# A change to a kernel

A Trainium2 kernel in raw Bass. Each change is traced through the code before it is run; then its result is given, and at the end why.

## The inputs

From the reference program:

~~~python
D_MODEL = 1024
BATCH = 1
SEQ = 512
DEPTH = 2
N_MEM = 256
N_HEADS = 4
HEAD_DIM = 64
BRANCH_W = N_HEADS * HEAD_DIM
N_BRANCH = 5
ROPE_THETA = 500000.0
ROT_64 = 16
ROT_32 = 8
Q_BLOCK = 128
IDX_HEADS = 8
IDX_DIM = 32
TOPK_MAX = 256
MOBA_BLOCK = 256
MOBA_TOPK = 3
MOBA_Q_CHUNK = 64
DIFF_DIM = 32
Q_LORA = 256
KV_LORA = 128
MLA_NOPE = 64
MLA_ROPE = 32
MLA_V = 64
DN_ALPHA = (2 * DEPTH) ** 0.25
DN_BETA = (8 * DEPTH) ** -0.25
LN_EPS = 1e-5
RMS_EPS = 1e-6
IN_LAYOUT = (
    ("a_q", BRANCH_W), ("a_k", BRANCH_W), ("a_v", BRANCH_W),
    ("i_q", IDX_HEADS * IDX_DIM), ("i_k", IDX_DIM), ("i_w", IDX_HEADS),
    ("b_q", BRANCH_W), ("b_k", BRANCH_W), ("b_v", BRANCH_W),
    ("c_q", BRANCH_W), ("c_k", BRANCH_W), ("c_v", BRANCH_W),
    ("d_cq", Q_LORA), ("d_ckv", KV_LORA), ("d_kr", MLA_ROPE),
    ("e_q", BRANCH_W),
    ("z", N_BRANCH * BRANCH_W),
    ("g", N_BRANCH * D_MODEL),
)
IN_WIDTH = sum(s for _, s in IN_LAYOUT)
def setup_inputs(seed: int = 0) -> dict:
    key = jax.random.key(seed)
    ks = jax.random.split(key, 16)
    f32 = jnp.float32
    def nrm(k, shape, scale):
        return jax.random.normal(k, shape, f32) * scale
    return {
        "x": nrm(ks[0], (BATCH, SEQ, D_MODEL), 1.0),
        "mem": nrm(ks[1], (BATCH, N_MEM, D_MODEL), 1.0),
        "ln0_g": 1.0 + nrm(ks[2], (D_MODEL,), 0.02),
        "ln0_b": nrm(ks[3], (D_MODEL,), 0.02),
        "w_in": nrm(ks[4], (DEPTH, D_MODEL, IN_WIDTH), D_MODEL ** -0.5),
        "mla_q_norm": 1.0 + nrm(ks[5], (DEPTH, Q_LORA), 0.02),
        "w_uq": nrm(ks[6], (DEPTH, Q_LORA, N_HEADS * (MLA_NOPE + MLA_ROPE)), Q_LORA ** -0.5),
        "mla_kv_norm": 1.0 + nrm(ks[7], (DEPTH, KV_LORA), 0.02),
        "w_ukv": nrm(ks[8], (DEPTH, KV_LORA, N_HEADS * (MLA_NOPE + MLA_V)), KV_LORA ** -0.5),
        "diff_lam": nrm(ks[9], (DEPTH, 4, DIFF_DIM), 0.1),
        "diff_norm": 1.0 + nrm(ks[10], (DEPTH, 2 * DIFF_DIM), 0.02),
        "w_mem_kv": nrm(ks[11], (DEPTH, D_MODEL, 2 * BRANCH_W), D_MODEL ** -0.5),
        "w_branch": nrm(ks[12], (DEPTH, N_BRANCH, BRANCH_W, D_MODEL), BRANCH_W ** -0.5 * DN_BETA),
        "w_out": nrm(ks[13], (DEPTH, D_MODEL, D_MODEL), D_MODEL ** -0.5 * DN_BETA),
        "ln_g": 1.0 + nrm(ks[14], (DEPTH, D_MODEL), 0.02),
        "ln_b": nrm(ks[15], (DEPTH, D_MODEL), 0.02),
    }
def setup_inputs(seed=0):
    import zlib
    import numpy as np
    out = dict(_drawn_inputs(seed))
    spreads = {}
    factors = {'mem': 7.104,
     'ln0_g': 2.775,
     'ln0_b': 2.668,
     'mla_q_norm': 8.0,
     'w_uq': 5.112,
     'mla_kv_norm': 8.0,
     'w_ukv': 3.924,
     'diff_lam': 8.0,
     'diff_norm': 8.0,
     'w_mem_kv': 6.735}
    for name, (base, spread) in spreads.items():
        noise = np.random.default_rng([zlib.crc32(name.encode()), seed]).standard_normal(out[name].shape)
        drawn = base * np.exp(spread * noise) if base else spread * noise
        out[name] = __import__('jax').numpy.asarray(drawn.astype(out[name].dtype))
    for name, factor in factors.items():
        out[name] = (out[name] * factor).astype(out[name].dtype)
    return out
~~~

## The kernel

This version passes the check below. Parts that the changes do not touch are left out, as marked.

~~~python
from contextlib import ExitStack
import numpy as np
import concourse.bass as bass
from concourse import mybir
F32 = mybir.dt.float32
F32R = mybir.dt.float32r
ALU = mybir.AluOpType
ACT = mybir.ActivationFunctionType
AX = mybir.AxisListType
P = 128
D = 1024
T = 512
DEPTH = 2
NT = T // P
KD = D // P
MEM = 256
NH = 4
HD = 64
BW = NH * HD
N_BRANCH = 5
IH, ID = 8, 32
TOPK = min(256, T // 4)
ROUNDS = TOPK // 8
QL, KVL = 256, 128
MR = 32
ROPE_THETA = 500000.0
ALPHA = (2 * DEPTH) ** 0.25
LN_EPS = 1e-5
RMS_EPS = 1e-6
MASKED = -1.0e30
TAKEN = -3.0e38
NAMES = [("a_q", BW), ("a_k", BW), ("a_v", BW), ("i_q", IH * ID), ("i_k", ID), ("i_w", IH),
         ("b_q", BW), ("b_k", BW), ("b_v", BW), ("c_q", BW), ("c_k", BW), ("c_v", BW),
         ("d_cq", QL), ("d_ckv", KVL), ("d_kr", MR), ("e_q", BW), ("z", N_BRANCH * BW), ("g", N_BRANCH * D)]
OFF = {}
# ... lines 36 to 39 left out
IN_WIDTH = _at
BRANCH = {b: i for i, b in enumerate("ABCDE")}
SCALE = {"A": HD ** -0.5, "B": HD ** -0.5, "C": (HD // 2) ** -0.5, "D": (HD + MR) ** -0.5, "E": HD ** -0.5}
UNITS = NT * NH
CHUNKS = {
# ... lines 45 to 54 left out
WIDTH = {c: sum(w for _, w in r) for c, r in CHUNKS.items()}
WIDTH["O0"] = WIDTH["O1"] = 512
ORDER = ["IX", "E", "A1", "A0", "B1", "B0", "gE0", "gE1", "gB0", "gB1", "C0", "C1", "D0", "D1",
         "gA0", "gA1", "gC0", "gC1", "gD0", "gD1", "O0", "O1"]
LAG_T, LAG_V = 2, 3
def att_steps(b):
    out = []
    for i in range(UNITS + LAG_V):
        out.append([("V", b, i - LAG_V)] if i >= LAG_V else [])
        if 0 <= i - LAG_T < UNITS:
            out[-1].append(("T", b, i - LAG_T))
        out.append([("S", b, i)] if i < UNITS else [])
    return out
def diff_steps():
    out = []
    for i in range(UNITS + 5):
        first, second, third = [], [], []
        if i < UNITS:
            first.append(("S", "C", 2 * i))
            second.append(("S", "C", 2 * i + 1))
        if 0 <= i - 1 < UNITS:
            second.insert(0, ("W", i - 1))
            third.append(("T", "C", i - 1))
        if 0 <= i - 2 < UNITS:
            third.insert(0, ("V", "C", i - 2))
        out += [first, second, third]
    return [x for x in out if x]
PLACES = [
    ("top of tile 1", ("A1", 0, 0, 1), ("A0", 0, 2, 1), 0.0),
    ("index scores", ("E", 0, 2, 0), ("A0", 0, 2, 1), 0.0),
    ("index transposes", ("IX", 1, 3, 0), ("E", 0, 2, 1), 0.0),
    ("top of tile 2", ("A0", 1, 1, 0), ("B1", 1, 3, 1), 0.0),
    ("E queries", ("E", 1, 2, 1), ("A1", 0, 0, 1), 0.0),
    ("E attention", ("A1", 0, 0, 0), ("A0", 1, 2, 1), 0.0),
    ("A queries and keys", ("A0", 1, 3, 1), ("B1", 0, 1, 0), 0.0),
    ("top of tile 3", ("B0", 1, 0, 1), ("gE1", 1, 1, 1), 0.0),
    ("E out", ("B1", 0, 1, 1), ("B1", 1, 2, 1), 0.0),
    ("B out", ("gE1", 1, 1, 1), ("gB0", 0, 2, 0), 0.0),
    ("B queries and keys", ("B0", 1, 2, 1), ("gE0", 0, 1, 0), 0.0),
    ("B attention", ("gE0", 0, 0, 0), ("gE1", 1, 1, 0), -0.05),
    ("A out", ("gB1", 1, 3, 1), ("C0", 1, 1, 0), 0.0),
    ("A attention", ("gB0", 0, 1, 1), ("gB1", 1, 1, 1), 0.0),
    ("norm gains", ("gB0", 1, 3, 0), ("gB0", 1, 3, 0), 0.0),
    ("C queries and keys", ("C1", 0, 3, 0), ("C1", 1, 1, 1), 0.0),
    ("C attention", ("C1", 1, 0, 0), ("gA1", 0, 3, 1), 0.0),
    ("lambda", ("gB1", 1, 3, 1), ("C1", 0, 1, 0), 0.0),
    ("roots and C norms", ("gA1", 1, 0, 0), ("gA1", 1, 3, 0), 0.0),
    ("D heads", ("gA1", 1, 0, 0), ("gA1", 1, 3, 1), 0.0),
    ("D norms", ("D0", 1, 1, 0), ("D1", 0, 2, 1), 0.0),
    ("D latents", ("D1", 0, 2, 1), ("D1", 1, 2, 1), 0.0),
    ("C out", ("gC0", 0, 0, 0), ("gC0", 0, 3, 1), 0.0),
    ("D attention", ("gC0", 0, 2, 0), ("gD0", 0, 1, 1), -0.1),
    ("D out", ("gD0", 0, 0, 1), ("gD0", 1, 0, 0), 0.0),
]
def plan():
    groups = [(c, kh, t, part) for c in ORDER for kh in range(2) for t in range(NT) for part in range(2)]
    at = {g: i for i, g in enumerate(groups)}
    extra = [[] for _ in groups]
    def spread(steps, first, last, bend=0.0):
        a, b = at[first], at[last]
        for i, s in enumerate(steps):
            x = i / len(steps)
            extra[a + int((b - a + 1) * ((1 - bend) * x + bend * x * x) + 1e-6)].extend(s)
    halves = [(c, kh) for c in ORDER for kh in range(2)]
    for i in range(1, len(halves)):
        c, kh = halves[i - 1]
        extra[at[(c, kh, 0, 0)]].append(("split",) + halves[i] + (0,))
        extra[at[(c, kh, 1, 0)]].append(("split",) + halves[i] + (1,))
        if c[0] == "g" and kh == 0:
            extra[at[(c, 0, 1, 0)]].append(("splitb", c))
    start = [("split", ORDER[0], 0, 0), ("split", ORDER[0], 0, 1), ("mkv", 0), ("xj", 0, 0), ("xj", 0, 1), ("mkv", 1), ("xj", 1, 0), ("xj", 1, 1)]
    extra[at[(ORDER[0], 0, 0, 1)]] += [("xj", 2, 0), ("xj", 2, 1)]
    extra[at[(ORDER[0], 0, 1, 1)]] += [("xj", 3, 0), ("xj", 3, 1)]
    def tiles(*kind):
        return [[kind + (t,)] for t in range(NT)]
    idx = [[("I", t, h)] for t in range(1, NT) for h in range(IH)]
    tops = [[[(kind, t, r)] for r in range(ROUNDS) for kind in ("top", "take")] for t in range(NT)]
    steps_of = {
        "index transposes": tiles("ixj"), "index scores": idx, "top of tile 1": tops[1],
        "top of tile 2": tops[2], "top of tile 3": tops[3] + [[("KB",)]],
        "E queries": tiles("ej"), "E attention": att_steps("E"), "E out": tiles("yj", "E"),
        "A queries and keys": tiles("qk", "A"), "A attention": att_steps("A"), "A out": tiles("yj", "A"),
        "B queries and keys": tiles("qk", "B"), "B attention": att_steps("B"), "B out": tiles("yj", "B"),
        "C queries and keys": tiles("qk", "C"), "C attention": diff_steps(), "C out": tiles("yj", "C"),
        "D norms": tiles("rms"), "roots and C norms": [[("R",)]] + tiles("F"), "D latents": tiles("cj"),
        "D heads": [[("du", 0)], [("du", 1)], [("dj", 0)], [("du", 2)], [("dj", 1)], [("du", 3)], [("dj", 2)], [("dj", 3)]],
        "D attention": att_steps("D"), "D out": tiles("yj", "D"),
        "norm gains": [[("prm",)]], "lambda": [[("lam",)]],
    }
    for name, first, last, bend in PLACES:
        spread(steps_of[name], first, last, bend)
    extra[at[("gD1", 1, 2, 0)]] += [("mj", 0, 0), ("mj", 0, 1)]
    extra[at[("gD1", 1, 3, 0)]] += [("mj", 1, 0), ("mj", 1, 1)]
    extra[at[("O0", 0, 0, 1)]] += [("mj", 2, 0), ("mj", 2, 1)]
    extra[at[("O0", 0, 1, 1)]] += [("mj", 3, 0), ("mj", 3, 1)]
    extra[at[("O1", 1, 1, 1)]] += [("l1", 0)]
    extra[at[("O1", 1, 2, 1)]] += [("l1", 1), ("l2", 0)]
    extra[at[("O1", 1, 3, 1)]] += [("l1", 2), ("l2", 1), ("l1", 3), ("l2", 2), ("l2", 3)]
    steps = list(start)
    for g, more in zip(groups, extra):
        steps.append(("grp",) + g)
        steps += more
    return steps
PLAN = plan()
SPLITS = [(c, kh) for c in ORDER for kh in range(2)]
def loads():
    out = []
    for c in ORDER:
        if c == "gB1":
            out.append(("prm", 0))
        out.append((c, 0))
        out.append((c, 1))
        if c[0] == "g":
            out.append(("wb", c))
        if c == "gA1":
            out.append(("du", 0))
    return out
LOADS = loads()
NRAW, NW = 2, 2
assert len(LOADS) % NRAW == 0 and len(SPLITS) % NW == 0
C_ID, C_MASK = 0, P
C_ROPE = C_MASK + T
R64, R32, RM = 0, 32, 48
ROPE_W = 48 + 2 * MR
C_LAM = C_ROPE + NT * ROPE_W
C_EPS = C_LAM + 2 * DEPTH
C_RE = C_EPS + 2
C_N = C_RE + 1
def constants():
    c = np.zeros((P, C_N), np.float32)
    p = np.arange(P)
    c[:, C_MASK + T - P:C_MASK + T] = np.where(p[None, :] <= p[:, None], 0.0, MASKED)
    c[:, C_ID:C_ID + P] = np.eye(P)
    for t in range(NT):
        pos = (t * P + p).astype(np.float32)
        for off, rot in ((R64, 16), (R32, 8), (RM, MR)):
            inv = np.float32(ROPE_THETA) ** (-np.arange(0, rot, 2, dtype=np.float32) / np.float32(rot))
            ang = pos[:, None] * inv[None, :].astype(np.float32)
            co, si = np.cos(ang), np.sin(ang)
            at = C_ROPE + t * ROPE_W + off
            c[:, at:at + 2 * rot] = np.concatenate([co, co, -si, si], 1)
    for layer in range(DEPTH):
        init = 0.8 - 0.6 * float(np.exp(-0.3 * layer))
        c[:, C_LAM + layer] = -init
        c[:, C_LAM + DEPTH + layer] = (1.0 - init) * 0.5
    c[:, C_EPS] = LN_EPS
# ... lines 201 to 204 left out
    def __init__(self, sem, known):
        self.sem, self.n, self.base, self.known = sem, 0, 0, known
    def step(self, key, by=1):
        self.n += by
        self.known.setdefault(key, self.n - self.base if key[0] != "first" else self.n)
        return by
    def layer(self, layer):
        if layer == 1:
            self.known.setdefault("per_layer", self.n - self.base)
        if layer == 0:
            self.known["ahead"] = self.n
        self.base = self.n
    def at(self, layer, key):
        if key[0] == "first":
            return self.known.get(key, 1)
        return self.known.get("ahead", 0) + layer * self.known.get("per_layer", 0) + self.known.get(key, 1)
def build(nc, known, x, mem, ln0_g, ln0_b, w_in, mla_q_norm, w_uq, mla_kv_norm, w_ukv, diff_lam,
          diff_norm, w_mem_kv, w_branch, w_out, ln_g, ln_b, consts, out):
    with ExitStack() as ctx:
        def sb(name, shape, dt=F32):
            return ctx.enter_context(nc.sbuf_tensor(name, shape, dt))
        def tally(name):
            return Tally(ctx.enter_context(nc.semaphore(name)), known.setdefault(name, {}))
        X = sb("residual", [P, NT, D])
        XTH = sb("stationary_head", [P, KD, T], F32R)
        XTL = sb("stationary_rest", [P, KD, T], F32R)
        M = sb("merged", [P, NT, D])
        MK_RAW = M[:].rearrange("p t d -> p (t d)").rearrange("p (s k n) -> p s k n", s=2, k=4)
        RAW = sb("raw_weights", [P, NRAW, 4 * 512])
        WH = sb("weights_head", [P, NW, 4 * 512], F32R)
        WL = sb("weights_rest", [P, NW, 4 * 512], F32R)
        WBH = sb("branch_weights_head", [P, 2, 512], F32R)
        WBL = sb("branch_weights_rest", [P, 2, 512], F32R)
        ST = sb("staged_features", [P, NT, 512])
        VZ = sb("values_and_gates", [P, 2, NT, 512])
        KC = sb("mla_keys", [P, 2, NH, HD + MR])
        QK = sb("queries_keys_T", [P, 4, T])
        QK2 = sb("queries_keys_T2", [P, 4, T])
        YTH = sb("branch_out_T_head", [P, 2, T], F32R)
        YTL = sb("branch_out_T_rest", [P, 2, T], F32R)
        IX_STAGE = M[:, :, 0:(IH + 1) * 3 * ID].rearrange("p t (h r c) -> p t h r c", h=IH + 1, r=3)
        IX_Q = [None, YTH, YTL, WBH]
        IX_K = WBL[:, 0, :]
        SM = sb("probabilities", [P, 2, T])
        PT = sb("probabilities_T", [P, T])
        TH = sb("activated", [P, 2, 512])
        SC_W = [0, 0, 2 * P, 5 * P]
        SC = sb("index_scores", [P, 9 * P])
        IW = sb("index_weights", [P, NT, IH])
        LN_IN = VZ[:, 0, :, :].rearrange("p t n -> p (t n)")
        MEM_IN = VZ[:, 1, :, :].rearrange("p t n -> p (t n)").rearrange("p (t d) -> p t d", t=2)
        MEMT = sb("memory_T", [P, KD, MEM])
        MKT = sb("memory_keys_T", [P, 2, MEM])
        MV = sb("memory_values", [P, 2, BW])
        PRM_N = QL + KVL + HD + 4 * ID
        PRM = sb("layer_norms", [P, PRM_N])
        CN = sb("consts_sb", [P, C_N])
        JNK = KC[:].rearrange("p a h c -> p (a h c)")[:, 0:QL]
        DS = sb("vector_scratch", [P, 512])
        DF = sb("diff_out", [P, BW])
        MAPS = [SM[:, 0, :], SM[:, 1, :], SC[:, 0:T], SC[:, T:2 * T]]
        CF = sb("map_factors", [P, 4])
        NMX = sb("negated_maxima", [P, 4])
        RS = sb("row_sums", [P, 2, 8])
        RI = sb("reciprocals", [P, 8])
        DEV = sb("deviations", [P, NT])
        MS = sb("mla_norm_sums", [P, NT, 4])
        CS = sb("diff_norm_sums", [P, 2, NT, NH])
        BNS = sb("half_tile_stats", [P, NT, 12])
        BN = sb("norm_stats", [P, 16])
        LAM = sb("lambdas", [P, 8])
        DN = PRM[:, QL + KVL:QL + KVL + HD]
        TOP = sb("top_eight", [P, 8])
        G = [ctx.enter_context(nc.psum_tensor(f"product{i}", [P, 512], F32)) for i in range(NT)]
        U = ctx.enter_context(nc.psum_tensor("branch_product", [P, 512], F32))
        S = ctx.enter_context(nc.psum_tensor("scores", [P, 512], F32))
        TP = ctx.enter_context(nc.psum_tensor("transposed", [P, 512], F32))
        O = ctx.enter_context(nc.psum_tensor("context", [P, 512], F32))
# ... lines 283 to 290 left out
        stored = tally("stored")
        gemm = tally("product_done")
        u_done = tally("branch_product_done")
        s_done = tally("scores_done")
# ... lines 295 to 313 left out
        final = tally("branch_tile_ready")
        rest = tally("rest_of_stationary")
        summed = tally("squares_summed")
        residual = tally("residual_added")
# ... lines 318 to 322 left out
        def new_layer(mine, layer):
            for c in mine:
                c.layer(layer)
        ident = CN[:, C_ID:C_ID + P]
        def mask(w):
            return CN[:, C_MASK + T - w:C_MASK + T]
        def rope(t, off, half):
            at = C_ROPE + t * ROPE_W + off
            return CN[:, at:at + 2 * half], CN[:, at + 2 * half:at + 3 * half], CN[:, at + 3 * half:at + 4 * half]
        def raw_slot(item):
            return LOADS.index(item) % NRAW
        def w_slot(c, kh):
            return SPLITS.index((c, kh)) % NW
        def half_view(buf, slot, c):
            w = WIDTH[c]
            return buf[:, slot, 0:4 * w].rearrange("p (k n) -> p k n", k=4)
        def unit(b, u, maps=1):
            t, j = divmod(u, NH * maps)
            return t, j, MEM if b == "E" else (t + 1) * P
        def score_unit(b, u):
            return unit(b, u, 2 if b == "C" else 1)
        def probs(b, u):
            return MAPS[u % 4] if b == "C" else MAPS[u % 2]
        def vz(b):
            return 0 if b in "AC" else 1
        def before(key_step):
            same = [s for s in PLAN if s[0] == key_step[0]]
            i = same.index(key_step)
            return same[i - 1] if i else None
        block = ctx.enter_context(nc.Block())
        @block.sync
        def _(sp):
            def load_x(t):
                sp.dma_start(X[:, t, :], x[0, t * P:(t + 1) * P, :]).then_inc(x_in[t].sem, x_in[t].step(("first", t), 16))
            def load_mk(L, kh):
                sp.dma_start(MK_RAW[:, kh], w_mem_kv[L, kh * 512:(kh + 1) * 512, :].rearrange(
                    "(k p) n -> p k n", p=P)).then_inc(mk_in[kh].sem, mk_in[kh].step(("mk",), 16))
# ... lines 360 to 372 left out
            for L in range(DEPTH):
                new_layer([*raw, ln_in], L)
                for i, item in enumerate(LOADS):
# ... lines 376 to 380 left out
                    else:
                        old, Lo = None, 0
                    if old is None:
                        pass
                    elif old[0] == "du":
# ... lines 386 to 403 left out
                    elif item[0] == "prm":
                        at = 0
                        for src, w in ((mla_q_norm[L], QL), (mla_kv_norm[L], KVL), (diff_norm[L], HD),
                                       (diff_lam[L].rearrange("a b -> (a b)"), 4 * ID)):
                            key = item if at + w == PRM_N else ("part", "prm", at)
                            sp.dma_start(RAW[:, s, at:at + w], src.partition_broadcast(P)).then_inc(sem.sem, sem.step(key, 16))
                            at += w
# ... lines 411 to 414 left out
                    else:
                        c, kh = item
                        view = half_view(RAW, s, c)
                        at, ranges = 0, CHUNKS[c]
                        for j, (c0, w) in enumerate(ranges):
                            key = item if j == len(ranges) - 1 else ("part", c, kh)
                            sp.dma_start(view[:, :, at:at + w],
                                         w_in[L, kh * 512:(kh + 1) * 512, c0:c0 + w].rearrange("(k p) n -> p k n", p=P)).then_inc(sem.sem, sem.step(key, 16))
# ... lines 423 to 432 left out
                    sp.wait_ge(gained.sem, gained.at(DEPTH - 1, ("last",)))
# ... lines 434 to 436 left out
        def _(pool):
            def offset(L, t, key, b):
                pool.wait_ge(gained.sem, gained.at(L, key))
                nc.gpsimd.tensor_tensor(X[:, t, :], X[:, t, :], b, ALU.add).then_inc(normed.sem, normed.step(key))
            for t in range(NT - 1):
                offset(0, t, ("first", t), LN_IN[:, D:2 * D])
            for L in range(DEPTH):
                new_layer([lo_done, normed, prm_copied], L)
                for step in PLAN:
                    if step[0] == "l2" and step[1] < NT - 1:
                        offset(L, step[1], ("t", step[1]), LN_IN[:, D:2 * D])
                    if step[0] == "prm":
                        if L > 0:
                            pool.wait_ge(final.sem, final.at(L - 1, ("D", NT - 1)))
                        rw = raw[raw_slot(("prm", 0))]
                        pool.wait_ge(rw.sem, rw.at(L, ("prm", 0)))
                        nc.gpsimd.tensor_copy(PRM[:], RAW[:, raw_slot(("prm", 0)), 0:PRM_N]).then_inc(prm_copied.sem, prm_copied.step(("prm",)))
                    if step[0] == "split":
                        item, piece = step[1:3], step[3]
                        pool.wait_ge(head.sem, head.at(L, step))
                        sw, sr, n = w_slot(*item), raw_slot(item), 2 * WIDTH[item[0]]
                        half = slice(piece * n, (piece + 1) * n)
                        nc.gpsimd.tensor_tensor(WL[:, sw, half], RAW[:, sr, half], WH[:, sw, half].bitcast(F32),
                                                ALU.subtract).then_inc(lo_done.sem, lo_done.step(item if piece else step))
                    elif step[0] == "splitb":
                        item = ("wb", step[1])
                        pool.wait_ge(head.sem, head.at(L, item))
                        sr = raw_slot(item)
                        nc.gpsimd.tensor_tensor(WBL[:].rearrange("p k n -> p (k n)"), RAW[:, sr, 0:1024],
                                                WBH[:].rearrange("p k n -> p (k n)").bitcast(F32),
                                                ALU.subtract).then_inc(lo_done.sem, lo_done.step(item))
        @block.tensor
        def _(pe):
            freed = {}
            def claim(bank):
                if bank in freed:
                    c, L, key = freed.pop(bank)
                    pe.wait_ge(c.sem, c.at(L, key))
            def product3(dst, xh, xl, wh, wl, start, stop):
                nc.tensor.matmul(dst, xh, wh, start=start, stop=False)
                nc.tensor.matmul(dst, xh, wl, start=False, stop=False)
                return nc.tensor.matmul(dst, xl, wh, start=False, stop=stop)
            pe.wait_ge(ident_in.sem, ident_in.at(0, ("first", "i")))
            for t in range(2):
                pe.wait_ge(mem_in[t].sem, mem_in[t].at(0, ("first", "m")))
                for j in range(4):
                    for i in range(2):
                        last = nc.tensor.transpose(G[j][:, (2 * i + t) * P:(2 * i + t + 1) * P],
                                                   MEM_IN[:, t, (2 * j + i) * P:(2 * j + i + 1) * P], ident)
                    if t == 1:
                        last.then_inc(t_done.sem, t_done.step(("first", "mem", j)))
                        freed[f"G{j}"] = (moved, 0, ("first", j))
            for L in range(DEPTH):
                new_layer([gemm, u_done, s_done, t_done, v_done, m_done], L)
                for step in PLAN:
                    kind = step[0]
                    if kind == "grp":
                        _, c, kh, t, part = step
                        w = WIDTH[c]
                        if kh == 0 and part == 0:
                            claim(f"G{t}")
                        if c == ORDER[0] and kh == 0:
                            pe.wait_ge(rest.sem, rest.at(L, ("x", t, 1)))
                        if c[0] == "O" and kh == 0:
                            pe.wait_ge(rest.sem, rest.at(L, ("m", t, 1)))
                        if t == 0 and part == 0:
                            pe.wait_ge(lo_done.sem, lo_done.at(L, (c, kh)))
                        wh, wl = (half_view(b, w_slot(c, kh), c) for b in (WH, WL))
                        for k in range(2 * part, 2 * part + 2):
                            kk = 4 * kh + k
                            last = product3(G[t][:, 0:w], XTH[:, kk, t * P:(t + 1) * P], XTL[:, kk, t * P:(t + 1) * P],
                                            wh[:, k, :], wl[:, k, :], kk == 0, kk == KD - 1)
                        if part == 0:
                            continue
                        last.then_inc(gemm.sem, gemm.step((c, kh, t)))
                        if kh == 1:
                            if c in ("A0", "B0", "C0", "IX"):
                                freed[f"G{t}"] = (copied, L, (c, t))
                            elif c[0] == "g":
                                freed[f"G{t}"] = (act_out, L, (c, t))
                            elif c[0] == "O":
                                freed[f"G{t}"] = (residual, L, (c, t))
                            elif c == "D0":
                                freed[f"G{t}"] = (gated, L, (c, t))
                            else:
                                freed[f"G{t}"] = (used, L, (c, t))
                            if c[0] == "g":
                                claim("U")
                                if t == 0:
                                    pe.wait_ge(lo_done.sem, lo_done.at(L, ("wb", c)))
                                    pe.wait_ge(rest.sem, rest.at(L, ("y", c[1], NT - 1)))
                                for k in range(2):
                                    last = product3(U[:], YTH[:, k, t * P:(t + 1) * P], YTL[:, k, t * P:(t + 1) * P],
                                                    WBH[:, k, :], WBL[:, k, :], k == 0, k == 1)
                                last.then_inc(u_done.sem, u_done.step((c, t)))
                                freed["U"] = (used, L, (c, t))
                    elif kind == "mkv":
                        kh = step[1]
                        banks = [("G0", G[0]), ("G1", G[1]), ("U", U), ("S", S)]
                        if kh == 0:
                            for name, _ in banks:
                                claim(name)
                            if L == 0:
                                for j in range(4):
                                    pe.wait_ge(moved.sem, moved.at(0, ("first", j)))
                        pe.wait_ge(mk_in[kh].sem, mk_in[kh].at(L, ("mk",)))
                        for k in range(4):
                            kk = 4 * kh + k
                            for j in range(2):
                                nc.tensor.matmul(banks[j][1][:, 0:MEM], MK_RAW[:, kh, k, j * P:(j + 1) * P], MEMT[:, kk, :],
                                                 start=kk == 0, stop=kk == KD - 1)
                            for j in range(2):
                                last = nc.tensor.matmul(banks[2 + j][1][:, 0:BW], MEMT[:, kk, j * P:(j + 1) * P],
                                                        MK_RAW[:, kh, k, BW:2 * BW], start=kk == 0, stop=kk == KD - 1)
                        last.then_inc(m_done.sem, m_done.step(step))
                        for j, (name, _) in enumerate(banks):
                            freed[name] = (copied, L, ("mkv", j))
                    elif kind in ("xj", "mj"):
                        _, t, j = step
                        name, bank = ("TP", TP) if j == 0 else ("O", O)
                        claim(name)
                        if kind == "xj":
                            if L == 0 and t == NT - 1:
                                pe.wait_ge(gained.sem, gained.at(0, ("first", "last")))
                            elif L == 0:
                                pe.wait_ge(normed.sem, normed.at(0, ("first", t)))
                            elif t == NT - 1:
                                pe.wait_ge(gained.sem, gained.at(L - 1, ("last",)))
# ... lines 565 to 570 left out
                        for i in range(4):
                            k = 4 * j + i
                            last = nc.tensor.transpose(bank[:, i * P:(i + 1) * P], src[:, t, k * P:(k + 1) * P], ident)
                        last.then_inc(t_done.sem, t_done.step(step))
                        freed[name] = (rest, L, (kind[0], t, j))
                    elif kind == "yj":
                        _, b, t = step
                        claim("TP")
                        pe.wait_ge(final.sem, final.at(L, (b, t)))
                        for i in range(2):
                            last = nc.tensor.transpose(TP[:, i * P:(i + 1) * P], VZ[:, vz(b), t, BW + i * P:BW + (i + 1) * P], ident)
                        last.then_inc(t_done.sem, t_done.step(step))
                        freed["TP"] = (rest, L, ("y", b, t))
                    elif kind == "ixj":
                        t = step[1]
                        pe.wait_ge(roped.sem, roped.at(L, ("IX", t)))
                        for g, (name, bank) in enumerate((("TP", TP), ("S", S))):
                            if t == 0:
                                continue
                            claim(name)
                            for i in range(4):
                                last = nc.tensor.transpose(bank[0:3 * ID, i * P:(i + 1) * P],
                                                           IX_STAGE[:, t, 4 * g + i].rearrange("p r c -> p (r c)"), ident)
                            last.then_inc(t_done.sem, t_done.step(("ixq", t, g)))
                            freed[name] = (moved, L, ("ixq", t, g))
                        claim("U")
                        nc.tensor.transpose(U[0:3 * ID, 0:P], IX_STAGE[:, t, IH].rearrange("p r c -> p (r c)"),
                                            ident).then_inc(t_done.sem, t_done.step(step))
                        freed["U"] = (moved, L, step)
                    elif kind in ("ej", "qk", "cj", "dj"):
                        t = step[-1]
                        claim("TP")
                        if kind == "ej":
                            pe.wait_ge(copied.sem, copied.at(L, ("E", t)))
# ... lines 605 to 615 left out
                        for i in range(n):
                            last = nc.tensor.transpose(TP[0:w, i * P:(i + 1) * P], src[:, i * w:(i + 1) * w], ident)
                        last.then_inc(t_done.sem, t_done.step(step))
                        freed["TP"] = (moved, L, step)
                        if kind == "dj":
                            claim("S")
                            for i in range(n):
                                last = nc.tensor.transpose(S[0:w, i * P:(i + 1) * P], KC[:, t % 2, i, :], ident)
                            last.then_inc(t_done.sem, t_done.step(("dk", t)))
                            freed["S"] = (moved, L, ("dk", t))
                    elif kind == "du":
                        t = step[1]
                        claim("S")
                        claim("O")
                        if t == 0:
                            rw = raw[raw_slot(("du", 0))]
# ... lines 632 to 634 left out
                        for k in range(2):
                            nc.tensor.matmul(S[:, 0:384], QK2[:, k, t * P:(t + 1) * P], wv[:, k * 384:(k + 1) * 384],
                                             start=k == 0, stop=k == 1)
                        nc.tensor.matmul(O[:], QK2[:, 2, t * P:(t + 1) * P], wv[:, 768:1280],
                                         start=True, stop=True).then_inc(m_done.sem, m_done.step(step))
                        freed["S"] = (copied, L, ("dq", t))
                        freed["O"] = (copied, L, ("dk", t))
                    elif kind == "I":
                        _, t, h = step
                        claim("U")
                        if h == 0:
                            pe.wait_ge(moved.sem, moved.at(L, ("ixj", t)))
                        w = (t + 1) * P
                        nc.tensor.matmul(U[:, 0:w], IX_Q[t][0:3 * ID, h // 4, (h % 4) * P:(h % 4 + 1) * P], IX_K[0:3 * ID, 0:w],
                                         start=True, stop=True).then_inc(s_done.sem, s_done.step(step))
                        freed["U"] = (act_out, L, step)
                    elif kind == "S":
                        _, b, u = step
                        t, j, w = score_unit(b, u)
                        claim("S")
                        if j == 0:
                            need = {"E": ("ej", t), "D": ("dk", t)}.get(b, ("qk", b, t))
                            pe.wait_ge(moved.sem, moved.at(L, need))
                            if b == "E" and u == 0:
                                pe.wait_ge(copied.sem, copied.at(L, ("mkv", 3)))
                        q = slice(t * P, (t + 1) * P)
# ... lines 661 to 668 left out
                        else:
                            r = slice(64 * (j % 2), 64 * (j % 2) + 64)
                            qk = QK2 if b == "A" else QK
                            lhs, rhs, row = qk[r, j // 2, q], qk[r, 2 + j // 2, 0:w], r.start
                        nc.tensor.matmul(S[:, 0:w], lhs, rhs, start=True, stop=True,
                                         tile_position=(row, 0)).then_inc(s_done.sem, s_done.step(step))
                        freed["S"] = (masked, L, (b, u))
                    elif kind == "T":
                        _, b, u = step
                        t, j, w = unit(b, u)
                        claim("TP")
                        if b == "C":
                            pe.wait_ge(joined.sem, joined.at(L, ("W", u)))
# ... lines 682 to 684 left out
                        for i in range(w // P):
                            last = nc.tensor.transpose(TP[:, i * P:(i + 1) * P], src[:, i * P:(i + 1) * P], ident)
                        last.then_inc(t_done.sem, t_done.step(step))
                        freed["TP"] = (moved, L, step)
                    elif kind == "V":
                        _, b, u = step
                        t, j, w = unit(b, u)
                        if j == 0:
                            claim("O")
                            if b == "D":
                                pe.wait_ge(copied.sem, copied.at(L, ("dk", t)))
# ... lines 696 to 698 left out
                        for i in range(w // P):
                            v = MV[:, i, j * HD:(j + 1) * HD] if b == "E" else VZ[:, vz(b), i, j * HD:(j + 1) * HD]
                            last = nc.tensor.matmul(O[:, j * HD:(j + 1) * HD], PT[:, i * P:(i + 1) * P], v,
                                                    start=i == 0, stop=i == w // P - 1)
                        last.then_inc(v_done.sem, v_done.step((b, u)))
# ... lines 704 to 706 left out
        def _(act):
            th_n = [0]
            th_users = []
            def th_slot(L, key):
                n = th_n[0]
                if n >= 2:
                    Lo, ko = th_users[n - 2]
                    act.wait_ge(used.sem, used.at(Lo, ko))
                th_n[0] += 1
                th_users.append((L, key))
                return n % 2
            def copy(dst, src, scale=1.0):
                return nc.scalar.activation(dst, src, ACT.Copy, scale=scale)
            def chain(ins):
                ins.then_inc(a_chain.sem, a_chain.step(("n",)))
                act.wait_ge(a_chain.sem, a_chain.n)
            def normalize(L, t, key):
                act.wait_ge(summed.sem, summed.at(L, key + ("scale",)))
                nc.scalar.activation(X[:, t, :], X[:, t, :], ACT.Identity, bias=BN[:, 4 * t + 3:4 * t + 4],
                                     scale=BN[:, 4 * t + 2:4 * t + 3]).then_inc(scaled.sem, scaled.step(key))
# ... lines 727 to 735 left out
            for L in range(DEPTH):
                new_layer([head, act_out, copied, exped, moved, rooted, scaled, squared, a_chain], L)
                for step in PLAN:
                    kind = step[0]
                    if kind == "split":
# ... lines 741 to 744 left out
                        if i >= NW:
                            act.wait_ge(gemm.sem, gemm.at(L, SPLITS[i - NW] + (NT - 1,)))
                        elif L > 0:
                            act.wait_ge(gemm.sem, gemm.at(L - 1, SPLITS[len(SPLITS) - NW + i] + (NT - 1,)))
                        n = 2 * WIDTH[item[0]]
                        half = slice(piece * n, (piece + 1) * n)
                        copy(WH[:, i % NW, half], RAW[:, raw_slot(item), half]).then_inc(head.sem, head.step(step))
                    elif kind == "splitb":
                        item = ("wb", step[1])
# ... lines 754 to 769 left out
                    elif kind in ("xj", "mj"):
                        _, t, j = step
                        act.wait_ge(t_done.sem, t_done.at(L, step))
                        bank = TP if j == 0 else O
                        copy(XTH[:, 4 * j:4 * j + 4, t * P:(t + 1) * P], bank[:].rearrange("p (k n) -> p k n", k=4)).then_inc(moved.sem, moved.step(step))
                    elif kind == "yj":
                        _, b, t = step
# ... lines 777 to 832 left out
                    elif kind == "R":
# ... lines 834 to 837 left out
                        nc.scalar.activation(CS[:, 1], CS[:, 0], ACT.Sqrt, scale=1.0 / HD,
                                             bias=CN[:, C_RE:C_RE + 1]).then_inc(rooted.sem, rooted.step(("C",)))
                    elif kind == "grp":
                        _, c, kh, t, part = step
                        if kh == 0 or part == 0:
                            continue
                        if c in ("A0", "B0", "C0"):
                            act.wait_ge(gemm.sem, gemm.at(L, (c, 1, t)))
                            copy(ST[:, t, :], G[t][:]).then_inc(copied.sem, copied.step((c, t)))
                        elif c == "IX":
                            act.wait_ge(gemm.sem, gemm.at(L, (c, 1, t)))
                            copy(IW[:, t, :], G[t][:, 288:296], scale=(IH * ID) ** -0.5).then_inc(copied.sem, copied.step(("iw", t)))
                            copy(ST[:, t, 0:288], G[t][:, 0:288]).then_inc(copied.sem, copied.step((c, t)))
                        elif c in ("E", "A1", "B1", "C1", "D1"):
                            s = th_slot(L, (c, t))
                            act.wait_ge(gemm.sem, gemm.at(L, (c, 1, t)))
                            z0 = 0 if c == "D1" else BW
                            nc.scalar.activation(TH[:, s, 0:BW], G[t][:, z0:z0 + BW], ACT.Tanh, scale=0.5).then_inc(act_out.sem, act_out.step((c, t)))
                            if c != "D1":
                                copy(VZ[:, vz(c[0]), t, 0:BW], G[t][:, 0:BW]).then_inc(copied.sem, copied.step((c, t)))
                        elif c == "D0":
                            act.wait_ge(gemm.sem, gemm.at(L, (c, 1, t)))
                            copy(ST[:, t, 384:416], G[t][:, 384:416]).then_inc(copied.sem, copied.step((c, t)))
                            if t > 0:
# ... lines 862 to 865 left out
                        elif c[0] == "g":
                            s = th_slot(L, (c, t))
                            act.wait_ge(gemm.sem, gemm.at(L, (c, 1, t)))
                            nc.scalar.activation(TH[:, s, :], G[t][:], ACT.Tanh, scale=0.5).then_inc(act_out.sem, act_out.step((c, t)))
                        elif c == "O1":
# ... lines 871 to 874 left out
        def _(dve):
            th_n = [0]
            latest = []
            def note(tally, key):
                latest[:] = [tally, tally.n + 1]
                return tally.step(key)
            def settle():
                if latest:
                    dve.wait_ge(latest[0].sem, latest[1])
            def go(ins):
                ins.then_inc(v_chain.sem, v_chain.step(("n",)))
            def chain(ins):
                ins.then_inc(v_chain.sem, v_chain.step(("n",)))
                dve.wait_ge(v_chain.sem, v_chain.n)
            def rotate(xv, heads, half, t, off, ticks):
# ... lines 890 to 899 left out
                ins = nc.vector.tensor_tensor(xv[:, :, 0:2 * half], c, r, ALU.add)
                if ticks is None:
                    chain(ins)
                else:
                    ins.then_inc(roped.sem, note(roped, ticks))
            def half_stats(t, j):
                return nc.vector.bn_stats(BNS[:, t, 6 * j:6 * j + 6], X[:, t, j * 512:(j + 1) * 512])
            def stats(t, key):
                chain(half_stats(t, 1))
                nc.vector.bn_aggr(BN[:, 4 * t:4 * t + 2], BNS[:, t, :]).then_inc(summed.sem, note(summed, key))
            def scale(L, t, root_key, key):
                dve.wait_ge(rooted.sem, rooted.at(L, root_key))
                chain(nc.vector.reciprocal(BN[:, 4 * t + 2:4 * t + 3], DEV[:, t:t + 1]))
                nc.vector.scalar_tensor_tensor(out=BN[:, 4 * t + 3:4 * t + 4], in0=BN[:, 4 * t:4 * t + 1], scalar=-1.0,
                                               in1=BN[:, 4 * t + 2:4 * t + 3], op0=ALU.mult,
                                               op1=ALU.mult).then_inc(summed.sem, note(summed, key + ("scale",)))
            def gain(L, t, key, g):
                dve.wait_ge(scaled.sem, scaled.at(L, key))
                nc.vector.tensor_tensor(X[:, t, :], X[:, t, :], g, ALU.mult).then_inc(gained.sem, note(gained, key))
# ... lines 919 to 932 left out
            for L in range(DEPTH):
                new_layer([masked, joined, topped, inverted, used, gated, roped, final, rest, summed, residual, gained, v_chain], L)
                for step in PLAN:
                    kind = step[0]
# ... lines 937 to 949 left out
                                                    ALU.add).then_inc(gained.sem, note(gained, ("last",)))
                    elif kind in ("xj", "mj"):
# ... lines 952 to 954 left out
                        q = slice(t * P, (t + 1) * P)
                        nc.vector.tensor_tensor(XTL[:, 4 * j:4 * j + 4, q], bank[:].rearrange("p (k n) -> p k n", k=4),
                                                XTH[:, 4 * j:4 * j + 4, q].bitcast(F32), ALU.subtract).then_inc(rest.sem, note(rest, (kind[0], t, j)))
                    elif kind == "yj":
                        _, b, t = step
                        dve.wait_ge(moved.sem, moved.at(L, step))
                        q = slice(t * P, (t + 1) * P)
                        nc.vector.tensor_tensor(YTL[:, :, q], TP[:, 0:2 * P].rearrange("p (k n) -> p k n", k=2),
                                                YTH[:, :, q].bitcast(F32), ALU.subtract).then_inc(rest.sem, note(rest, ("y", b, t)))
                    elif kind == "du":
                        t = step[1]
# ... lines 966 to 1000 left out
                    elif kind == "S":
                        _, b, u = step
                        t, j, w = score_unit(b, u)
                        dve.wait_ge(s_done.sem, s_done.at(L, step))
                        if b == "A" and t > 0:
                            bias = SC[:, SC_W[t]:SC_W[t] + w]
                        elif b == "E":
# ... lines 1008 to 1012 left out
                    elif kind == "V":
                        _, b, u = step
                        t, j, w = unit(b, u)
                        z = VZ[:, vz(b), t, BW:2 * BW]
                        if b != "C" and j == NH - 1:
                            dve.wait_ge(used.sem, used.at(L, (b + "1" if b != "E" else b, t)))
                            dve.wait_ge(v_done.sem, v_done.at(L, (b, u)))
# ... lines 1020 to 1024 left out
                            nc.vector.scalar_tensor_tensor(out=z, in0=DS[:, 0:BW], scalar=0.5, in1=z, op0=ALU.mult,
                                                           op1=ALU.mult).then_inc(final.sem, note(final, (b, t)))
                        if b == "C" and j == NH - 1:
                            dve.wait_ge(v_done.sem, v_done.at(L, (b, u)))
                            settle()
# ... lines 1030 to 1078 left out
                    elif kind == "grp":
# ... lines 1080 to 1123 left out
                        elif c[0] == "O":
                            cc = int(c[1])
                            xc = X[:, t, cc * 512:(cc + 1) * 512]
                            dve.wait_ge(gemm.sem, gemm.at(L, (c, 1, t)))
                            nc.vector.scalar_tensor_tensor(out=xc, in0=G[t][:], scalar=0.5 / ALPHA, in1=xc, op0=ALU.mult,
                                                           op1=ALU.add).then_inc(residual.sem, note(residual, (c, t)))
# ... lines 1130 to 1136 left out
_INS = ["x", "mem", "ln0_g", "ln0_b", "w_in", "mla_q_norm", "w_uq", "mla_kv_norm", "w_ukv", "diff_lam",
        "diff_norm", "w_mem_kv", "w_branch", "w_out", "ln_g", "ln_b"]
def kernel(**inputs):
# ... lines 1140 to 1146 left out
    for _ in range(2):
        nc = _bacc.Bacc("TRN2", target_bir_lowering=False, num_devices=1)
        args = [nc.dram_tensor(name, a.shape, _mybir.dt.from_np(a.dtype), kind="ExternalInput").ap()
                for name, a in arrays.items()]
        args.append(nc.dram_tensor("out_0_dram", (1, T, D), _mybir.dt.float32, kind="ExternalOutput").ap())
# ... lines 1152 to 1155 left out
~~~

## The check

Each version is built for the chip and then run in the instruction-level simulator with its race detector on. The run must end, and the outputs must be finite and agree with the reference within bounds. A version can fail by a data race, a semaphore race, a deadlock, NaN or inf, wrong values, a read of memory that it has not written, or a refusal by the build. The simulator fills memory that was never written with NaN and refuses most reads of bytes that still belong to an earlier tile.

## Change 1, to the kernel above

~~~diff
--- before.py
+++ after.py
@@ -108,6 +108,7 @@
 ]
 def plan():
     groups = [(c, kh, t, part) for c in ORDER for kh in range(2) for t in range(NT) for part in range(2)]
+    assert NT % 2 == 0
     at = {g: i for i, g in enumerate(groups)}
     extra = [[] for _ in groups]
     def spread(steps, first, last, bend=0.0):
@@ -493,22 +494,31 @@
                     if kind == "grp":
                         _, c, kh, t, part = step
                         w = WIDTH[c]
-                        if kh == 0 and part == 0:
-                            claim(f"G{t}")
-                        if c == ORDER[0] and kh == 0:
-                            pe.wait_ge(rest.sem, rest.at(L, ("x", t, 1)))
-                        if c[0] == "O" and kh == 0:
-                            pe.wait_ge(rest.sem, rest.at(L, ("m", t, 1)))
+                        low, quarter = t - t % 2, 2 * (t % 2) + part
+                        pair = (low, low + 1)
+                        if quarter == 0:
+                            if kh == 0:
+                                for i in pair:
+                                    claim(f"G{i}")
+                            if c == ORDER[0] and kh == 0:
+                                for i in pair:
+                                    pe.wait_ge(rest.sem, rest.at(L, ("x", i, 1)))
+                            if c[0] == "O" and kh == 0:
+                                for i in pair:
+                                    pe.wait_ge(rest.sem, rest.at(L, ("m", i, 1)))
                         if t == 0 and part == 0:
                             pe.wait_ge(lo_done.sem, lo_done.at(L, (c, kh)))
-                        wh, wl = (half_view(b, w_slot(c, kh), c) for b in (WH, WL))
-                        for k in range(2 * part, 2 * part + 2):
-                            kk = 4 * kh + k
-                            last = product3(G[t][:, 0:w], XTH[:, kk, t * P:(t + 1) * P], XTL[:, kk, t * P:(t + 1) * P],
-                                            wh[:, k, :], wl[:, k, :], kk == 0, kk == KD - 1)
+                        wh, wl = (half_view(b, w_slot(c, kh), c)[:, quarter, :] for b in (WH, WL))
+                        kk = 4 * kh + quarter
+                        for left, right in ((XTH, wh), (XTH, wl), (XTL, wh)):
+                            for i in pair:
+                                last = nc.tensor.matmul(G[i][:, 0:w], left[:, kk, i * P:(i + 1) * P], right,
+                                                        start=kk == 0 and left is XTH and right is wh,
+                                                        stop=kk == KD - 1 and left is XTL)
+                                if quarter == 3 and left is XTL:
+                                    last.then_inc(gemm.sem, gemm.step((c, kh, i)))
                         if part == 0:
                             continue
-                        last.then_inc(gemm.sem, gemm.step((c, kh, t)))
                         if kh == 1:
                             if c in ("A0", "B0", "C0", "IX"):
                                 freed[f"G{t}"] = (copied, L, (c, t))
~~~

### Trace

1. The diff, in order.
 - `plan()`: `assert NT % 2 == 0`.
 - PE, `grp` start: `claim(f"G{i}")` and the `rest` waits move to `quarter == 0`, for both tiles of a pair.
 - PE, product: one step now does one `kk` for tiles `low` and `low + 1` (banks G0/G1 or G2/G3), reading XTH, XTL, WH and WL.
 - PE, `gemm`: the increments for both tiles come at `quarter == 3`; the one at the end of each tile's `part == 1` goes.
 - The `freed[...]` entries and the U product stay at each tile's `part == 1`.

2. The assert. `NT = T // P` = 512 / 128 = 4, and 4 % 2 = 0, so it holds.

3. Coverage of the sums. Steps (t, part) = (0,0), (0,1), (1,0), (1,1) give quarter 0, 1, 2, 3 with pair (0,1); steps (2,0) to (3,1) give the same with pair (2,3). With kh = 0, kk runs over 0..3, and with kh = 1 over 4..7. Each tile gets XTH·wh, XTH·wl and XTL·wh for each kk, which are the three products of `product3`. `start` is true once per bank, at kk 0 on the first product. `stop` comes at kk 7 on XTL. G0 and G1 are separate `psum_tensor`s of 512 fp32, so each fills its own bank and neither start flag clears the other's bits. The Trainium skill's PSUM page confines that clear to one 2 KiB bank. The values are sound.

4. Indexing. `half_view(...)[:, quarter, :]` is [P, w], as `wh[:, k, :]` was. `left is XTH` compares the tensor objects themselves and `right is wh` compares the loop's own object, so both tests behave as intended.

5. Early claims and `rest` waits. At (IX,0,0,0) the waits are for `("x", 0, 1)` and `("x", 1, 1)`; `xj` for tiles 0 and 1 is in `start`. At (IX,0,2,0) they are for tiles 2 and 3; `xj` 3 follows (IX,0,1,1), so it is already issued. `mj` 2 and 3 follow (O0,0,0,1) and (O0,0,1,1), before (O0,0,2,0). Could claiming G1 one tile early close a cycle? Its releaser belongs to the previous chunk's grp step for tile 1, which is earlier in every engine's PLAN. These waits can be met.

6. Weight slots. `lo_done` is waited at t = 0, part 0, before the first read. ACT refills a slot after `gemm.at(L, SPLITS[i - NW] + (NT - 1,))`, and key t = 3 is still incremented on the last matmul that reads the slot. This covers both tiles.

7. Tally values. The order of the `gemm` keys is still (c,kh,0), (1), (2), (3). The value for an even tile is therefore the same number, but it is reached later: for tile 0 at step (1,1) instead of (0,1), and for tile 2 at step (3,1) instead of (2,1).

8. Who waits for an even tile? ACT walks the same PLAN and at `("grp", c, 1, t, 1)`, for every c but O0 and O1, executes `act.wait_ge(gemm.sem, gemm.at(L, (c, 1, t)))`; for O0 and O1 it is DVE that waits for it. For even t, PE meets that only two grp steps later. The extras attached to (c,1,t,1) and (c,1,t+1,0) lie between. In that window PE must not need anything that ACT produces in the window, because ACT is held before all of it. Does PE need such a thing?

9. The IX window. The range "index transposes" starts at (IX,1,3,0) and ends at (E,0,2,1): 8 slots and 4 entries, placed at 0, 2, 4, 6. Only `ixj` 0 falls inside the window (IX,1,2,1)/(IX,1,3,0). It waits for `roped` ("IX",0) and claims U, released by the `mkv` copy. The place of that rotate on DVE is left out, so nothing is concluded from it.

10. The E windows, counting (E,0,0,0) as 0. They are slots 9, 10 and 13, 14. "E queries" runs from (E,1,2,1) = 8 + 4 + 1 = 13 to (A1,0,0,1) = 17, which is 5 slots for 4 entries. `int(5 * i / 4)` gives 0, 1, 2, 3. So `ej` 0 follows grp (E,1,2,1) and `ej` 1 follows grp (E,1,3,0). Both lie before grp (E,1,3,1).

11. PE's `grp` and `ej` steps through that window.
 - grp (E,1,2,1): quarter 1, no `gemm` increment.
 - `ej` 0: `claim("TP")`, wait for `copied` ("E", 0), transposes, then `freed["TP"] = (moved, L, step)`. ACT's copy for E tile 0 sits at grp (E,1,0,1). That needs gemm (E,1,0), given at (E,1,1,1), so it is met.
 - grp (E,1,3,0): quarter 2, no increment.
 - `ej` 1: `claim("TP")` pops (moved, L, ("ej", 0)) and waits for it.
 No other step can have taken TP in between: neither attention nor `xj` has a step here, and the last `ixj` is at slot -2 + 6 = 4.

12. ACT through the same window. `moved` is in ACT's `new_layer` list, so it is ACT that increments it. ACT's body for `ej` is left out, but ACT reaches it only after its body for grp (E,1,2,1). For c = "E" that body is printed: wait for `gemm.at(L, ("E", 1, 2))`. That key is incremented only at quarter 3 with `low` = 2, which is PE's grp (E,1,3,1), behind `ej` 1.

13. Could another increment satisfy the wait? `gemm` rises only at quarter 3. Before (E,1,3,1) the last increment was key (E,1,1), one short of the value for (E,1,2). ACT therefore stays blocked, and PE waits on `moved` for ever. In the old order the (E,1,2) increment came at grp (E,1,2,1) itself, before `ej` 0, so there was no cycle.

14. Remaining places. The "index scores" range starts at slot 4, with 34 slots and 24 entries. i = 15 gives int(21.25) = 21 and i = 16 gives int(22.67) = 22, which are absolute slots 25 and 26: (A1,1,0,1) and (A1,1,1,0). I(3,0) there claims U on `act_out` of I(2,7), while ACT waits for gemm (A1,1,0), due at (A1,1,1,1). This is a second cycle of the same kind, later.

15. Weighing. The arithmetic, banks and weight reuse hold. The first fault met is the cycle in layer 0 at E: PE at `ej` 1 waits for ACT's `moved` of `ej` 0, while ACT at grp (E,1,2,1) waits for PE's `gemm` of (E,1,2). It depends on program order alone, so it is certain on every schedule. No output is produced before it. The forecast is a hang.

Verdict before the run: it deadlocks (chance of passing: 3 in 100).

### Result

The version deadlocked.

~~~text
DeadlockException: Deadlock detected!
simulate(): machine quiescent with 19 timeline(s) still parked — deadlock:
  core 0 I-11105: parked on SemWait { wait: SyncWait { sync_type: semaphore, id: 122, ant_name: Some("activated_ready"), wait_mode: sem_ge_imm, wait_value: Some(10), wait_reg: None }, receive_overhead_ns: 11 }
  core 0 I-1118: parked on SemWait { wait: SyncWait { sync_type: semaphore, id: 125, ant_name: Some("transposed_moved"), wait_mode: sem_ge_imm, wait_value: Some(23), wait_reg: None }, receive_overhead_ns: 12 }
  core 0 I-357: parked on SemWait { wait: SyncWait { sync_type: semaphore, id: 121, ant_name: Some("head_split"), wait_mode: sem_ge_imm, wait_value: Some(11), wait_reg: None }, receive_overhead_ns: 35 }
[cut]
~~~

## Trying a fix

Steps 12 and 13 found it: `transposed_moved` 23 likely is `moved` of `ej` 0, awaited by PE; `activated_ready` 10 likely is ("E", 2), stuck behind ACT's `gemm` wait. The repair must finish each even tile by its own `part == 1`, which also clears step 14.

~~~diff
--- before.py
+++ after.py
@@ -495,7 +495,6 @@
                         _, c, kh, t, part = step
                         w = WIDTH[c]
-                        low, quarter = t - t % 2, 2 * (t % 2) + part
-                        pair = (low, low + 1)
-                        if quarter == 0:
+                        pair = () if t % 2 else (t, t + 1)
+                        if part == 0:
                             if kh == 0:
                                 for i in pair:
@@ -509,13 +508,14 @@
                         if t == 0 and part == 0:
                             pe.wait_ge(lo_done.sem, lo_done.at(L, (c, kh)))
-                        wh, wl = (half_view(b, w_slot(c, kh), c)[:, quarter, :] for b in (WH, WL))
-                        kk = 4 * kh + quarter
-                        for left, right in ((XTH, wh), (XTH, wl), (XTL, wh)):
-                            for i in pair:
-                                last = nc.tensor.matmul(G[i][:, 0:w], left[:, kk, i * P:(i + 1) * P], right,
-                                                        start=kk == 0 and left is XTH and right is wh,
-                                                        stop=kk == KD - 1 and left is XTL)
-                                if quarter == 3 and left is XTL:
-                                    last.then_inc(gemm.sem, gemm.step((c, kh, i)))
+                        for quarter in (2 * part, 2 * part + 1):
+                            wh, wl = (half_view(b, w_slot(c, kh), c)[:, quarter, :] for b in (WH, WL))
+                            kk = 4 * kh + quarter
+                            for left, right in ((XTH, wh), (XTH, wl), (XTL, wh)):
+                                for i in pair:
+                                    last = nc.tensor.matmul(G[i][:, 0:w], left[:, kk, i * P:(i + 1) * P], right,
+                                                            start=kk == 0 and left is XTH and right is wh,
+                                                            stop=kk == KD - 1 and left is XTL)
+                                    if quarter == 3 and left is XTL:
+                                        last.then_inc(gemm.sem, gemm.step((c, kh, i)))
                         if part == 0:
                             continue
~~~

Both tiles of a pair now finish at the even tile's `part == 1`, so `gemm` for even tiles comes at its old step and for odd tiles earlier. The interleaving, the key order and the values stay. Odd steps keep only `freed` and the U product. The remaining risk is the early claim of G1 and G3 where a left-out release sits late; the printed places put the releases before it. A pass is likely. Chance of passing: 90 in 100.

The patched version passed the check.

The run confirms that the products now finish in time and that claiming the odd bank early closes no cycle on the simulator; the patched version was not run on a chip. The patch cures the fault: both increments come by the even tile's `part == 1`, which also removes the second cycle. It gives up the spread over four steps, so odd steps hold no products into the `G` banks. Finishing each even tile by its own `part == 1` was enough but not required: for the two cycles found, an increment ahead of `ej` 1 and one ahead of I(3,0) would do. The forecast's placing of the releases rests partly on left-out lines.

## Why change 1 failed

Each engine issues its instructions in order. An increment may therefore move later only if its engine, on the way there, waits for nothing that depends, directly or through other engines, on what the blocked engine produces later. Before the change, each tile's `gemm` increment came at its own `part == 1`, ahead of the extras of that step.

The rule comes from the code's program order and semaphore waits. A chip would hang too: the Trainium skill's page on debugging hangs names unsatisfiable semaphore waits as a cause.

The trace in hindsight. The forecast of a hang was right. Steps 10 to 13 decided it. One sentence of step 5 is too broad: for IX, G1 is released by the `mkv` copy (`freed[name] = (copied, L, ("mkv", j))`), and for D1 by DVE's `rms` step for tile 1 (`gated`), not by a previous chunk's `grp` step. That copy belongs to `start`, and `rms` 1 follows grp (D0,1,2,1), so both are earlier in PLAN and the step's conclusion stands. Step 5 also spoke of every releaser though some DVE lines are unprinted; the patched version keeps the early claims and passes.

Step 12 used ACT's unprinted `ej` body, but only its place in PLAN matters. Step 9 left a doubt about `ixj` 0; PE went on to `ej` 1, which stands after every `ixj` in PLAN, so that window did not stop it. Step 14's second cycle recounts correctly to (A1,1,0,1) and (A1,1,1,0). The run stopped before it, and the patched version does not have it, since gemm (A1,1,0) again comes at (A1,1,0,1), ahead of I(3,0).

To carry over. When a change delays a semaphore increment on one engine, list every step between the old and new increment points, and check whether the delayed engine waits there for anything that depends, directly or through a third engine, on what the blocked engine produces later in its own order.
